# A change to a kernel

A Trainium2 kernel in Tile. Each change is traced through the code before it is run; then its result is given, and at the end why.

## The inputs

From the reference program:

~~~python
D_MODEL = 1024
BATCH = 1
SEQ = 4096
DEPTH = 1
HEAD_DIM = 64
MIX_WIDTH = D_MODEL
ATTN_WIDTH = MIX_WIDTH // 2
ATTN_Q_HEADS = ATTN_WIDTH // HEAD_DIM
ATTN_KV_HEADS = 2
KV_WIDTH = ATTN_KV_HEADS * HEAD_DIM
WINDOW = 128
ATTN_BLOCK = 128
RWKV_WIDTH = MIX_WIDTH // 4
RWKV_HEADS = RWKV_WIDTH // HEAD_DIM
DECAY_LORA = 64
ICLR_LORA = 64
RWKV_LN_EPS = 64e-5
GLA_VAL_WIDTH = MIX_WIDTH // 4
GLA_HEADS = 4
GLA_VAL_DIM = GLA_VAL_WIDTH // GLA_HEADS
GLA_KEY_WIDTH = GLA_VAL_WIDTH // 2
GLA_KEY_DIM = GLA_KEY_WIDTH // GLA_HEADS
GLA_GATE_LORA = 16
GLA_GATE_NORMALIZER = 16.0
GLA_CHUNK = 64
IN_SPLITS = (ATTN_WIDTH, KV_WIDTH, KV_WIDTH, ATTN_WIDTH,
             3 * RWKV_WIDTH, RWKV_WIDTH,
             GLA_KEY_WIDTH, GLA_KEY_WIDTH, GLA_VAL_WIDTH, GLA_VAL_WIDTH)
IN_WIDTH = 2 * ATTN_WIDTH + 2 * KV_WIDTH + 4 * RWKV_WIDTH + 2 * GLA_KEY_WIDTH + 2 * GLA_VAL_WIDTH
NORM_EPS = 1e-6
kernel_name = "hybrid_swa_rwkv7_gla_parallel_heads"
~~~

The reference program's inputs, by name, type and shape:

~~~text
x: float32 [1, 4096, 1024]
c: float32 [1, 1024]
ada_w: float32 [1, 1024, 3072]
ada_b: float32 [1, 3072]
norm_pre: float32 [1, 1024]
norm_post: float32 [1, 1024]
w_in: float32 [1, 1024, 3072]
w_out: float32 [1, 1024, 1024]
attn_sinks: float32 [1, 8]
rwkv_mu_rkv: float32 [1, 768]
rwkv_mu_w: float32 [1, 1024]
rwkv_mu_a: float32 [1, 1024]
rwkv_w0: float32 [1, 256]
rwkv_w1: float32 [1, 1024, 64]
rwkv_w2: float32 [1, 64, 256]
rwkv_a0: float32 [1, 256]
rwkv_a1: float32 [1, 1024, 64]
rwkv_a2: float32 [1, 64, 256]
rwkv_k_k: float32 [1, 256]
rwkv_k_a: float32 [1, 256]
rwkv_r_k: float32 [1, 4, 64]
rwkv_ln_w: float32 [1, 256]
rwkv_ln_b: float32 [1, 256]
gla_gk1: float32 [1, 1024, 16]
gla_gk2: float32 [1, 16, 128]
gla_gk_b: float32 [1, 128]
gla_norm_w: float32 [1, 64]
~~~

## The kernel

This version passes the check below. Parts that the changes do not touch are left out, as marked.

~~~python
import itertools
import math
from contextlib import ExitStack
import numpy as np
import concourse.bass as bass
import concourse.tile as tile
from concourse import mybir
from concourse._compat import with_exitstack
F16 = mybir.dt.float16
F32 = mybir.dt.float32
BF16 = mybir.dt.bfloat16
I32 = mybir.dt.int32
# ... lines 13 to 17 left out
P = 128
D = 1024
T = 4096
NT = 256
NS = T // NT
KD = D // P
HD = 64
# ... lines 25 to 34 left out
LANES = ((0.06, 1.04e-3, VL), (0.02, 1.0e-3, AL), (0.1, 2.3e-3, 0.0), (0.0, 1e-3 / 2.4, PL), (0.05, 0.0, 2.0))
SIZE = {F16: 2, BF16: 2, F32: 4, I32: 4}
ENGINES = ("PE", "DVE", "Activation", "Pool", "SP")
HOP_FROM = {"PE": 0.037, "DVE": 0.034, "Activation": 0.034, "Pool": 0.06, "SP": 0.6}
HOP_INTO = {"PE": 0.02, "Pool": 0.04, "SP": 0.03}
# ... lines 40 to 42 left out
    def tile(self, shape, dt, bufs=None, **kw):
        t = self.pool.tile(shape, dt, **kw) if bufs is None else self.pool.tile(shape, dt, bufs=bufs, **kw)
        self.held[t.tensor.name] = self.bufs if bufs is None else bufs
        self.home[t.tensor.name] = self
        self.names.append(t.tensor.name)
        return t
class Step:
    __slots__ = ("ins", "eng", "occ", "lat", "table", "array", "bytes", "half", "rank", "needs", "turn", "start", "end", "then", "joint")
class Order:
# ... lines 52 to 57 left out
    def region(self, ap):
# ... lines 59 to 67 left out
        if key not in self.masks:
            at = np.zeros(1, np.int64) + key[0]
            for s, n in key[1]:
                at = (at[:, None] + s * np.arange(n)[None, :]).reshape(-1)
# ... lines 72 to 79 left out
        st.ins, st.eng, st.table, st.array, st.bytes, st.then = r.ins, str(eng.engine).split(".")[-1], None, None, 0, []
        st.joint = self.joint
        st.half, st.rank = None, len(self.steps) + self.lag
# ... lines 83 to 187 left out
    def pin(self):
# ... lines 189 to 207 left out
        cells, mode, table, pipe, half = [0.0] * 16, None, None, 0.0, {}
        last, count = {}, 0
        while count < len(steps):
            e = min((e for e in ENGINES if ready[e]), key=lambda e: max(free[e], min(ready[e].values())))
            now = max(free[e], min(ready[e].values())) + 1e-9
            at = sorted((k for k, t in ready[e].items() if t <= now), key=lambda k: (steps[k].rank, k))
            k = at[0]
            if e == "PE" and mode is not None and steps[k].array[0] != mode:
                same = [q for q in at if steps[q].array[0] == mode]
                wait = max(now - ready[e][q] for q in at if steps[q].array[0] != mode)
# ... lines 218 to 220 left out
            for k in bursts.get(k, [k]):
                st, t = steps[k], max(first, free[e])
                if e == "PE":
                    m, at, passes, took, issue = st.array
# ... lines 225 to 247 left out
                for q in st.then:
                    to, h = steps[q], head[q]
                    left[h] -= 1
                    at = t if k in to.turn else 0.0
                    if k in to.needs and e != to.eng:
                        at = max(at, st.end + HOP_FROM[e] + HOP_INTO.get(to.eng, 0.0))
                    elif k in to.needs and (e == "SP" or e != "PE" and to.needs[k]):
                        at = max(at, st.end + (0.05 if e == "SP" else 0.03))
# ... lines 256 to 259 left out
class Model:
# ... lines 261 to 267 left out
    def bank(self, tag):
# ... lines 269 to 274 left out
class Lane:
# ... lines 276 to 278 left out
    def __getattr__(self, name):
        f = getattr(self.eng, name)
        def call(*args, **kw):
# ... lines 282 to 309 left out
            else:
                at = 0
# ... lines 312 to 315 left out
                else:
                    at = len(self.busy)
# ... lines 318 to 339 left out
def hybrid_kernel(ctx, tc, x, vecs, rows, adaw, w1, wl, w2, wo, w2aug, a2, gk2, cst, ctr, ctg, abias, out):
    nc = tc.nc
    model = Model(tc)
    V = Lane(model, nc.vector, *LANES[0])
    S = Lane(model, nc.scalar, *LANES[1])
    G = Lane(model, nc.gpsimd, *LANES[2])
    PE = Lane(model, nc.tensor, *LANES[3], serial=True)
    SP = Lane(model, nc.sync, *LANES[4])
    def pool_of(at, name, bufs=1, **kw):
        return model.order.pool(at.enter_context(tc.tile_pool(name=name, bufs=bufs, **kw)), bufs)
# ... lines 350 to 374 left out
        V.tensor_single_scalar(e, ss.bitcast(I32), 23, op=ALU.logical_shift_right)
        V.tensor_single_scalar(e, e, 1, op=ALU.add)
        V.tensor_single_scalar(e, e, 1, op=ALU.logical_shift_right)
        e2 = st.tile([P, 1], I32, tag="p2f", name="p2f")
        V.tensor_scalar(e2, e, -1, 204, op0=ALU.mult, op1=ALU.add)
        V.tensor_single_scalar(sc.bitcast(I32), e2, 23, op=ALU.logical_shift_left)
        V.tensor_single_scalar(e, e, 50, op=ALU.add)
        V.tensor_single_scalar(inv.bitcast(I32), e, 23, op=ALU.logical_shift_left)
# ... lines 383 to 407 left out
        V.scalar_tensor_tensor(lo, s32, sc, hi, op0=ALU.mult, op1=ALU.subtract)
    ps = pool_of(ctx, "ps", 1, space=PSUM)
    def pst(tag, name, bufs=1):
        t = ps.tile([P, 512], F32, tag=tag, name=name, bufs=bufs)
        model.take(tag, bufs, t.tensor.name)
        return t
# ... lines 414 to 417 left out
    def mq(name):
        return pst("mq", name)
# ... lines 420 to 423 left out
    def t_x(name="xt"):
        return sp_.tile([P, 2, D], F32, tag="xt", name=name, bufs=1)
    def t_A(shape, name, dt=F32):
        return sp_.tile(shape, dt, tag="AT", name=name, bufs=2)
# ... lines 428 to 448 left out
    E = [dict() for _ in range(NS)]
# ... lines 450 to 453 left out
    done = set()
# ... lines 455 to 487 left out
    V.tensor_single_scalar(scol, scol, 0.5, op=ALU.mult)
    def gla_values(hT, W, vg, a, pv):
        if W["gv"][0].shape[-1] == 272:
            yield from proj_tok(pv[:, :272], W["gv"], 0, 272, hT, a * P)
        else:
            yield from proj_tok(pv[:, :256], W["gv"], 0, 256, hT, a * P)
            yield from proj_tok(pv[:, 256:272], W["gk1"], 0, 16, hT, a * P)
# ... lines 495 to 511 left out
    def gla_norm(osb, osq):
        S.activation(osq, osb, AF.Square)
        og = st.tile([P, 8], F32, tag="og", name="og")
        V.tensor_reduce(og, osq.rearrange("p a (h n) -> p (a h) n", n=HD), axis=AX.X, op=ALU.add)
        V.tensor_scalar(og, og, 1.0 / HD, 1e-5, op0=ALU.mult, op1=ALU.add)
        orr = st.tile([P, 8], F32, tag="orr", name="orr")
        rsqrt(orr, og, 8)
        o3 = osb.rearrange("p a (h n) -> p (a h) n", n=HD)
        V.tensor_tensor(o3, o3, orr.rearrange("p (g o) -> p g o", o=1).to_broadcast([P, 8, HD]), op=ALU.mult)
    def gla_mix(osb, dst, ot):
        for a in range(2):
            for b in range(2):
                PE.transpose(ot[:, b * NT + a * P : b * NT + (a + 1) * P], osb[:, a, b * P : (b + 1) * P], ident)
        S.activation(dst.rearrange("p b n -> p (b n)"), ot, AF.Identity, scale=vcol("gnw"))
# ... lines 526 to 536 left out
    with ExitStack() as p1:
        wk1 = [pool_of(p1, f"work1{n}", 1) for n in "abcd"]
        pp = pool_of(p1, "c1p", 1)
        order = (("hf", "gl", "b1", "zs", "gw", "cgc", "bl", "gk1s", "zl0", "zl1", "zl2", "ch", "cl", "cs"),
                 ("zb0", "zb1", "zb2", "ta", "ep", "em", "b2", "KB"),
                 ("qg", "kg", "egp", "egm", "vg", "c2", "kt", "cd", "em0"))
        def wt(shape, name, bufs=1, dt=F32, tag=None):
            tag = tag or name
            n = next((n for n, tags in enumerate(order) if tag in tags), 3)
            return wk1[n].tile(shape, dt, tag=tag, name=name, bufs=bufs)
# ... lines 547 to 556 left out
        RING = ("RA", "UV", "KB", "RA", "AT", "AT", "AT", "AT")
        stc = itertools.count()
        atq = []
        def half_tile(tag=None):
            tag = tag or RING[next(stc) % len(RING)]
            if tag == "AT":
                if not atq:
                    t = t_A([P, 2, 1024], "stg")
# ... lines 565 to 571 stand in the diff
        nc.scalar.dma_start(rmask, cst[1])
        nc.scalar.dma_start(gmask, cst[2])
        CT = pp.tile([P, 130], F32, name="CT")
        nc.scalar.dma_start(CT, ctr)
        CTG = pp.tile([P, 129], F32, name="CTG")
        nc.scalar.dma_start(CTG, ctg)
        w2s = pp.tile([HD, 256], F32, name="w2s")
        nc.scalar.dma_start(w2s, w2aug[0:HD, :])
        w0s = pp.tile([HD, 256], F32, name="w0s")
        nc.scalar.dma_start(w0s, w2aug[HD : HD + 1, :].to_broadcast([HD, 256]))
        a2s = pp.tile([P, 256], F32, name="a2s")
# ... lines 583 to 585 left out
        tdelta = pp.tile([P, P], F32, name="tdelta")
        nc.scalar.dma_start(tdelta, cst[5])
        tmask = pp.tile([P, 32], F32, name="tmask")
# ... lines 589 to 591 left out
        def load_x(i):
            xt = t_x()
            SP.dma_start(xt, x[i * NT : (i + 1) * NT, :].rearrange("(a p) d -> p a d", p=P))
            E[i]["xt"] = xt
        Wt = {}
        gvh = wk1[0].tile([P, KD, 272], F16, name="gvh")
        gvl = wk1[0].tile([P, KD, 272], F16, name="gvl")
        for name in ("gv", "gk1", "L", "k", "r", "v", "gqk"):
            inv = cp.tile([P, 1], F32, name="iv" + name)
            Wt[name] = (gvh, gvl, inv) if name in ("gv", "gk1") else (wslot(name + "h"), wslot(name + "l"), inv)
# ... lines 602 to 608 left out
        def split_w(name, pieces, cols=slice(0, 256), plain=False):
            hi, lo, inv = Wt[name][0][:, :, cols], Wt[name][1][:, :, cols], Wt[name][2]
# ... lines 611 to 626 left out
        def finish_w(name):
            inv = Wt[name][2]
# ... lines 629 to 634 left out
            elif name == "gqk":
                V.tensor_single_scalar(gq_s, inv, 32.0 ** -0.5, op=ALU.mult)
            done.add(("W" + name, 0))
        gq_s = cp.tile([P, 1], F32, name="gq_s")
        mu_s = pp.tile([P, 6], F32, name="mu_s")
        mu_c = pp.tile([P, 6], F32, name="mu_c")
# ... lines 641 to 647 left out
        def early():
            yield from split_w("gv", gvp)
            yield from split_w("gk1", [(slice(0, KD), gks)], slice(256, 272))
            L32 = [(slice(4 * h, 4 * h + 4), half_tile(("BK", "UV")[h]).rearrange("p (k c) -> p k c", k=4)) for h in range(2)]
# ... lines 652 to 657 left out
            yield from split_w("L", L32)
        adp = pst("at", "adp")
# ... lines 660 to 697 left out
        V.tensor_scalar(gs, gs, hscale, None, op0=ALU.mult)
        V.tensor_scalar(sh, sh, hscale, None, op0=ALU.mult)
        for name in ("gv", "gk1", "L"):
            finish_w(name)
        late = [(name, w_pieces(n)) for name, n in (("k", 2), ("r", 3), ("v", 4), ("gqk", 1))]
        def stage_l(_):
            for name, p in late:
                yield from split_w(name, p)
                finish_w(name)
        lnb8 = pp.tile([P, 1], F32, name="lnb8")
        V.memset(lnb8, 8.0 * LN2)
        a0h = pp.tile([P, 2], F32, name="a0h")
        V.tensor_single_scalar(a0h, vcol("a0"), 0.5, op=ALU.mult)
        kkh = pp.tile([P, 2], F32, name="kkh")
        V.tensor_single_scalar(kkh, vcol("kk"), 0.5, op=ALU.mult)
        kah = pp.tile([P, 2], F32, name="kah")
        V.tensor_single_scalar(kah, vcol("ka"), 0.5, op=ALU.mult)
        kam = pp.tile([P, 2], F32, name="kam")
        V.tensor_scalar(kam, vcol("ka"), -0.5, 1.0, op0=ALU.mult, op1=ALU.add)
        lnx = pp.tile([P, 4], F32, name="lnx")
        for b in range(2):
            for hb in range(2):
                for n, nm in enumerate(("lnw", "lnb")):
                    V.tensor_copy(lnx[64 * b : 64 * b + 64, 2 * n + hb : 2 * n + hb + 1], vcol(nm, b)[64 * hb : 64 * hb + 64])
        Sst = [pp.tile([P, 2, HD], F32, name=f"Sst{j}") for j in range(2)]
        Gst = [pp.tile([P, 256], F32, name=f"Gst{j}") for j in range(2)]
# ... lines 724 to 730 stand in the diff
        for j in range(2):
            V.tensor_copy(w0p[j], w0s)
            V.tensor_tensor(w0s, w0s, w0p[j], op=ALU.subtract)
            V.tensor_scalar(w0p[j], w0p[j], ident[0:HD, j : j + 1], None, op0=ALU.mult)
        V.tensor_add(w0p[0], w0p[0], w0p[1])
        V.scalar_tensor_tensor(w0p[1], w0s, ident[0:HD, 2:3], w0p[0], op0=ALU.mult, op1=ALU.add)
        tfs = [pp.tile([P, 8, HD], F32, name=f"tf{j}") for j in range(2)]
        for j in range(2):
            G.memset(tfs[j], 0.0)
        td = pp.tile([P, 8, 32], F32, name="td")
        G.memset(td, 0.0)
        gmax = cp.tile([P, 1], F32, name="gmax")
        G.memset(gmax, 0.0)
        def wo_squares(h):
# ... lines 745 to 753 left out
            yield [sst, "mq"]
            sp = mq("wssp")
# ... lines 756 to 759 left out
        def wo_group(k, c):
            left, right = [wt([P, 256], "cs", 2) for _ in range(2)]
            for t, k8 in ((left, k), (right, 4 + k)):
                for h in range(2):
                    col = c * P + h * 512
                    at = (col // 256) * 2048 + k8 * 256 + col % 256
                    SP.dma_start(t[:, h * P : (h + 1) * P], wo[:, at : at + P])
# ... lines 767 to 860 left out
        def stage_a(i):
# ... lines 862 to 877 left out
            for a in range(2):
                V.tensor_scalar(xs[a], xs[a], rsx[:, a : a + 1], None, op0=ALU.mult)
                yield [xt, "tr"]
            hT = t_hT()
            e["hT"] = hT
            for kp in range(KD // 2):
                tag = "tr" if i else ("tr", "y", "sq", "tr")[kp]
                tp = pst(tag, "tp").rearrange("p (a n) -> p a n", a=2)
# ... lines 886 to 895 left out
                yield [hf, "tr"] if i else None
            SP.dma_start(hscr[i], hT.rearrange("p a k t -> p (a k t)"))
        def stage_p(i):
# ... lines 899 to 903 left out
            G.memset(vg[:, :, 272:273], 1.0)
            for a in range(2):
                yield ["pj"]
                yield from gla_values(hT, Wt, vg, a, pjt("pv"))
            done.add(("vg", i))
            yield [("WL", 0), Wt["L"][1], "pj"]
            lp = pjt("lp")
            for b in (1, 0):
                yield from proj(lp[:, b * NT : (b + 1) * NT], Wt["L"], b * P, P, hT)
            bl = wt([P, NT + 1], "bl", 2)
            e["bl"] = bl
            S.activation(bl[:, 1 : NT + 1], lp[:, NT : 2 * NT], AF.Identity, scale=Wt["L"][2])
            if i == 0:
                G.memset(bl[:, 0:1], 0.0)
            else:
                G.tensor_copy(bl[:, 0:1], E[i - 1]["bl"][:, NT : NT + 1])
            x1 = b1([P, NT], "x1")
            e["x1"] = x1
            V.scalar_tensor_tensor(x1, lp[:, 0:NT], Wt["L"][2], bl[:, 0:NT], op0=ALU.mult, op1=ALU.add)
            done.add(("x1", i))
# ... lines 924 to 926 left out
            for n, nm in ((1, "k"), (0, "r"), (2, "v")):
                zb[n] = wt([P, 2, NT + 1], f"zb{n}", 1)
                yield [("W" + nm, 0), Wt[nm][1], "pj"]
                zz = pjt("zz")
                for b in range(2):
                    yield from proj(zz[:, b * NT : (b + 1) * NT], Wt[nm], b * P, P, hT)
                zs = wt([P, 2, NT + 1], "zs", 2)
                if i == 0:
                    G.memset(zs[:, :, 0:1], 0.0)
                else:
                    G.tensor_copy(zs[:, :, 0:1], E[i - 1]["zl"][n])
# ... lines 938 to 945 left out
                G.tensor_copy(zl, zs[:, :, NT : NT + 1])
                done.add(("z" + nm, i))
                yield
            yield [("Wgqk", 0), Wt["gqk"][1], "pj"]
            gqk = pjt("gqk")
            for b in range(2):
                yield from proj(gqk[:, b * NT : (b + 1) * NT], Wt["gqk"], b * P, P, hT)
            yield [("w", i)]
            qg = wt([P, 2, P], "qg", 2)
            kg = wt([P, 2, P], "kg", 2)
            e["qg"], e["kg"] = qg, kg
            V.scalar_tensor_tensor(qg, gqk[:, 0:NT].rearrange("p (a n) -> p a n", a=2), gq_s, e["egp"][:, :, 1:129],
                                   op0=ALU.mult, op1=ALU.mult)
            V.scalar_tensor_tensor(kg, gqk[:, NT : 2 * NT].rearrange("p (a n) -> p a n", a=2), Wt["gqk"][2],
                                   e["egm"][:, :, 1:129], op0=ALU.mult, op1=ALU.mult)
        def stage_d(i):
# ... lines 962 to 967 left out
            yield from gla_gate(vg, b1([17, NT], "zlT"), b1([P, NT], "ga"), gl, mt)
# ... lines 969 to 988 left out
            S.activation(uw, x1[0:64, :], AF.Tanh)
            yield [uw, ("z", i - 1), "m", "tr"]
            wps, aps = mt("wps"), pst("tr", "aps")
            joint()
            for n in range(2):
                cols = slice(n * NT, n * NT + NT)
                for h, hs in enumerate(half):
                    PE.matmul(aps[hs, cols], a2s[64:128, n * P + 64 * h : n * P + 64 * h + 64], x1[64:128, :], start=True, stop=True)
                    PE.matmul(wps[hs, cols], one16, w0p[1], start=True, stop=False)
                    PE.matmul(wps[hs, cols], uw[:, n * P + 64 * h : n * P + 64 * h + 64], w2s, start=False, stop=True)
# ... lines 999 to 1006 left out
            yield [gw, "m", "tr"]
# ... lines 1008 to 1010 left out
            cw = [pst(tag, "cw")[:, 0:260] for tag in ("m", "tr")]
# ... lines 1012 to 1018 left out
                                      start=True, stop=True)
            joint(False)
            for c in range(2):
# ... lines 1022 to 1030 stand in the diff
            V.tensor_copy(em0, em[:, :, 0, 0:1])
        def head_sums(sq, name):
            half = (slice(0, 64), slice(64, 128))
            sums = [pst(tag, name)[:, 0:NT] for tag in ("mq", "at")]
            joint()
            for b in range(2):
                for h in range(2):
                    rows = half[h ^ b]
                    PE.matmul(sums[b][half[h]], ones[rows, 0:HD], sq[rows, b, :], start=True, stop=True)
            joint(False)
            return sums
        def stage_qa(i):
# ... lines 1043 to 1051 left out
                S.activation(sq[half[1 - h], 1, :], k_[half[h], 1, :], AF.Square, scale=vcol("kk", 1)[half[h]])
            yield [sq, "mq", "at"]
            rn = b2([P, 2, NT], "rn")
            for b, np_ in enumerate(head_sums(sq, "np")):
# ... lines 1056 to 1062 stand in the diff
            e["k2"] = k2
            for b in range(2):
# ... lines 1065 to 1071 stand in the diff
            ems_ = em.rearrange("p b c n -> p (b c) n")[:, :, 1:65]
            KBf = KB.rearrange("p b c s n -> p (b c) s n")
            RAf = RA.rearrange("p b c s n -> p (b c) s n")
            V.tensor_mul(KBf[:, :, 0, :], ch(k2), ems_)
# ... lines 1076 to 1079 left out
            V.scalar_tensor_tensor(RAf[:, :, 0, :], kn.rearrange("p b (c n) -> p (b c) n", n=HD), -2.0,
                                   ep.rearrange("p b c n -> p (b c) n")[:, :, 0:64], op0=ALU.mult, op1=ALU.mult)
            V.scalar_tensor_tensor(ta, ta, 1.0, kn, op0=ALU.add, op1=ALU.mult)
            V.tensor_mul(KBf[:, :, 1, :], ch(ta), ems_)
            yield [("zr", i)]
            yield [zb[0]]
            r_ = zb[0][:, :, 1 : NT + 1]
# ... lines 1087 to 1093 stand in the diff
                aps_ = [pst(tag, "atp").rearrange("p (a b n) -> p a b n", a=2, b=2) for tag in ("at", "mq")]
                joint()
                for c2 in range(2):
                    for b in range(2):
                        for s, hb in corners:
                            c = 2 * g + c2
                            PE.matmul(aps_[hb][half[hb ^ s], c2, b, :], KB[half[hb], b, c, s, :],
                                      RA[half[hb], b, c].rearrange("p s n -> p (s n)"), start=(c2 == 0 and b == 0),
# ... lines 1102 to 1108 stand in the diff
            adr = e["adr"] = dp.tile([2, 4, 8, 16, 16], F32, name="adr", tag="adr", bufs=2)
            for par in range(2):
                ub = 64 - 64 * par
# ... lines 1112 to 1118 stand in the diff
            AS = wt([P, 16, 16], "AS", 1)
            for sgp in range(2):
                SP.dma_start(AS[64 * sgp : 64 * sgp + 64], adr.rearrange("a b g s t -> (a b g) s t"))
            G.memset(AS.rearrange("p s t -> p (s t)")[:, 0:256:17], 1.0)
            TT = cs3([P, 8, 16], "TT")
            G.tensor_copy(TT.rearrange("p s t -> p (s t)"), tdelta)
# ... lines 1125 to 1134 left out
            for sgp in range(2):
                SP.dma_start(tdv[:, 8 * sgp : 8 * sgp + 8, :], TT[64 * sgp : 64 * sgp + 64])
            yield [("qc", i - 1)]
            ATm = E[i]["ATm"] = wt([P, 8, 32], "ATm", 1)
# ... lines 1139 to 1145 stand in the diff
                for I in range(4):
                    o = 16 * (I % 2)
# ... lines 1148 to 1169 stand in the diff
                    PE.matmul(Xq[sl, g * 32 : g * 32 + 32], Xs[sl, g, :], td[sl, g, :], start=True, stop=True)
            tc0 = cs1([P, 8, 32], "tc0")
            V.tensor_tensor(fl(tc0), Xq[:, :256], fl(td), op=ALU.add)
            T0 = cs1([P, 8, 32], "T0")
            V.transpose(fl(T0), fl(tc0))
            yield [("q2", i - 2)]
            tf = E[i]["tf"] = tfs[i % 2]
            for par in range(2):
# ... lines 1178 to 1197 stand in the diff
                    PE.matmul(X2[ub : ub + 32, g * 32 : g * 32 + 32], Xs[ub + 32 : ub + 64, g, :],
                              tc0[ub + 32 : ub + 64, g, :], start=True, stop=True)
            for par in range(2):
                ub = 64 - 64 * par
# ... lines 1202 to 1207 stand in the diff
            qb = [cs2([P, 4, P], "qb") for _ in range(2)]
# ... lines 1209 to 1223 stand in the diff
                        PE.matmul(gap[hp][hk], kg[sl, a, hk], qb[a][sl, 2 * hp : 2 * hp + 2, :].rearrange("p h n -> p (h n)"),
                                  start=True, stop=True)
                joint(False)
# ... lines 1227 to 1240 stand in the diff
                yield [Gc, qb[a], "at"]
                op_ = pst("at", "op")
                joint()
                for ht in half:
                    PE.matmul(op_[ht, :NT], qg[:, a, ht], Gc, start=True, stop=False)
                for h in range(4):
                    for ht in half:
                        PE.matmul(op_[ht, h * 64 : h * 64 + 64], qb[a][:, h, ht], vg[:, a, h * 64 : h * 64 + 64],
# ... lines 1249 to 1259 stand in the diff
            e = E[i]
            zb, k2 = e["zb"], e["k2"]
            r_, v_ = [zb[n][:, :, 1 : NT + 1] for n in (0, 2)]
# ... lines 1263 to 1268 left out
            UV = wt([P, 2, 4, 2, HD], "UV", 2)
            bon = wt([P, 2, NT], "bon", 2)
            e["UV"], e["bon"] = UV, bon
            yield [zb[2], "mq"]
            vp = mq("vp").rearrange("p (a b h n) -> p a b h n", a=2, b=2, h=2)
# ... lines 1274 to 1276 left out
            for hb in range(2):
                for par in range(2):
                    S.copy(UV[half[hb], hb, par:4:2], vp[half[par], :, :, hb, :])
            yield [sq, "mq", "at"]
# ... lines 1281 to 1290 stand in the diff
                kp_ = mq("kp").rearrange("p (c h n) -> p c h n", c=4, h=2)
                for c in range(4):
                    PE.transpose(kp_[:, c].rearrange("p h n -> p (h n)"), KB[:, b, c].rearrange("p s n -> p (s n)"), ident)
                S.copy(BK[:, 0, :, b, :], kp_[:, :, 0, :])
                for s in range(2):
                    S.copy(BK[half[1 - s], 1, :, b, :], kp_[half[s], :, 1, :])
        def stage_q2(i):
            e = E[i]
            yield [("qc", i), ("v", i)]
            UV, AT, RA, cd, em0, bon, tf = [e[n] for n in ("UV", "AT", "RA", "cd", "em0", "bon", "tf")]
            yield [tf, "sq"]
            ysb = wt([P, 8, HD], "ysb", 1)
            yp = pst("y", "yp").rearrange("p (c b n) -> p c b n", c=4, b=2)
            half = (slice(0, 64), slice(64, 128))
            heads = [(b, hb) for b in range(2) for hb in range(2)]
            for c in range(4):
                sidx = 4 * i + c
                Sc = Sst[sidx % 2]
                Sn = Sst[(sidx + 1) % 2]
                if c == 0 and i > 0:
                    V.tensor_tensor(Sc, Sc, em0.to_broadcast([P, 2, HD]), op=ALU.mult)
# ... lines 1312 to 1318 stand in the diff
                    PE.matmul(yp[half[hb], c, b, :], RA[half[hb], b, c, 1, :], Sc[half[hb], b, :],
                              start=(c == 0 and b == 0), stop=False)
                rs = wt([P, 2, HD], "rs", 2)
                V.tensor_copy(rs, rp)
                yield [rs, "sq"]
                up = pst("sq", "up")[:, 0:P].rearrange("p (b n) -> p b n", b=2)
                for b, hb in heads:
                    PE.matmul(up[half[1 - hb], b, :], tf[half[1 - hb], 2 * c + b, :], rs[half[1 - hb], b, :],
                              start=(b == 0), stop=(b == 1))
                for hb in range(2):
                    S.copy(UV[half[1 - hb], hb, c], up[half[1 - hb]])
                yield [UV, "sq", ("k", i)]
                BK = e["BK"]
                sp_ = pst("sq", "sp")[:, 0:P].rearrange("p (b n) -> p b n", b=2)
                for b, hb in heads:
                    PE.matmul(sp_[half[hb], b, :], BK[:, hb, c, b, :], UV[:, hb, c, b, :], start=(b == 0), stop=(b == 1))
                st_ = wt([P, 2, HD], "Ss", 1)
# ... lines 1336 to 1342 stand in the diff
            bst = st.tile([P, 8, 6], F32, tag="bst", name="bst")
            mv = st.tile([P, 8, 2], F32, tag="mv", name="mv")
            for g in range(8):
# ... lines 1346 to 1351 left out
            V.tensor_tensor(ysb, ysb, mv[:, :, 0].rearrange("p (g o) -> p g o", o=1).to_broadcast([P, 8, HD]), op=ALU.subtract)
            V.tensor_tensor(ysb, ysb, yr.rearrange("p (g o) -> p g o", o=1).to_broadcast([P, 8, HD]), op=ALU.mult)
            yield [ysb, "mq"]
            yt = mq("yt").rearrange("p (c h n) -> p c h n", c=4, h=2)
# ... lines 1356 to 1359 left out
            for b, hb in heads:
                S.activation(mix[half[hb], b].rearrange("p (c n) -> p c n", c=4), yt[half[b], :, hb, :], AF.Identity,
                             scale=lnx[half[b], hb : hb + 1], bias=lnx[half[b], 2 + hb : 3 + hb])
# ... lines 1363 to 1366 left out
        for i in range(NS):
            streams((0, "q2", stage_q2, i), (1, "k", stage_k, i), (2, "qc", stage_qc, i), (3, "qb", stage_qb, i),
# ... lines 1369 to 1371 left out
        (wka, wkb, wkc, wkd), c1p = wk1, pp
# ... lines 1373 to 1376 left out
    wg, w2k, w2q, pp, w2p, w2v, w2m, w2o, wb, wx = [pool2(*n) for n in (
# ... lines 1378 to 1380 left out
    def wt(shape, name, bufs=1, dt=F32):
        return pools[name].tile(shape, dt, tag=name, name=name, bufs=bufs)
# ... lines 1383 to 1388 left out
    ab = pp.tile([P, 8, 256], BF16, name="ab")
# ... lines 1390 to 1394 left out
    def stage_w(_):
        load_h(0)
        order = (2, 0, 1, 3, 4, 5, 6)
        got = {}
        for n in order:
            slot = wslot if n < 5 else lambda name: wg.tile([P, KD, 256], F16, name=name)
            got[n] = load_2(n, slot(f"q{n}h"), slot(f"q{n}l"))
            if n == 1:
                load_h(1)
        Wq.extend(got[n] for n in range(7))
        a32 = t_A([P, 8, 256], "a32")
# ... lines 1406 to 1415 left out
    F = [dict() for _ in range(NS)]
# ... lines 1417 to 1424 left out
    def load_h(i):
        if i < NS and "hT" not in F[i]:
            F[i]["hT"] = t_hT()
            SP.dma_start(F[i]["hT"].rearrange("p a k t -> p (a k t)"), hscr[i])
    def qkv(i):
        yield [("s", i - 2)]
        f = F[i]
        load_h(i)
# ... lines 1433 to 1438 left out
        if i > 0:
            G.tensor_copy(kT[:, :, :, 0:P], F[i - 1]["kT"][:, :, :, NT : NT + P])
        yield ["pj"]
        kp = pjt("kp")
        yield from proj(kp[:, :NT], Wq[2], 0, P, hT)
        model.order.urgent = URGENT
        for kv in range(2):
            sl = lohi[kv]
            for o in lohi:
                S.activation(kT[o, kv, 0, P:], kp[sl, :NT], AF.Identity, scale=kq_s[sl])
            for o in lohi:
                V.scalar_tensor_tensor(kT[o, kv, 1, P:], kp[sl, :NT], kq_s[sl], kT[sl, kv, 0, P:],
                                       op0=ALU.mult, op1=ALU.subtract)
        model.order.urgent = 0
        for n in range(2):
            yield ["pj"]
            qp = pjt("qp")
            for b in range(2):
                yield from proj(qp[:, b * NT : (b + 1) * NT], Wq[n], b * P, P, hT)
# ... lines 1458 to 1464 left out
        yield ["mq"]
        vp = mq("vp")
        for a in range(2):
            yield from proj_tok(vp[:, a * P : (a + 1) * P], Wq[2], P, P, hT, a * P)
        model.order.urgent = URGENT
        S.activation(vt_.rearrange("p a n -> p (a n)"), vp[:, :NT], AF.Identity, scale=Wq[2][2])
        model.order.urgent = 0
        SP.dma_start(vscr[i].rearrange("(a p) c -> p a c", p=P), vt_)
        for a in range(2):
# ... lines 1474 to 1485 stand in the diff
                yield from proj(gp_[:, b * NT : (b + 1) * NT], Wq[3 + n], b * P, P, f["hT"])
            av = ag[:, 2 * n : 2 * n + 2, :].rearrange("p b n -> p (b n)")
            model.order.urgent = URGENT
# ... lines 1489 to 1495 stand in the diff
        q, kT, v4 = f["q"], f["kT"], f["v"]
        yield [q, kT, "at", "sq"]
        vblk = [F[i - 1]["v"][1] if i > 0 else None, *v4]
        mx = f["mx"] = wt([P, 4, NT], "mxa", 3)
        for a in range(2):
# ... lines 1501 to 1504 left out
            for jp in range(2):
                for kv in range(2):
                    sc = pst(("at", "sq")[kv], "sc").rearrange("p (j n) -> p j n", j=2)
# ... lines 1508 to 1516 left out
                if jp == 0:
                    yield ["at", "sq"]
# ... lines 1519 to 1545 left out
            tags = ("tr", "m", "y", "mq")
            yield [*pT, *v4, *tags]
            ov = [pst(tag, "ovp")[:, 0:P].rearrange("p (j n) -> p j n", j=4) for tag in tags]
# ... lines 1549 to 1562 left out
            yield ["at", "sq"]
    def block(i, n):
        f = F[i]
# ... lines 1566 to 1570 left out
    def stage_m(i):
        yield [("s", i), ("gates", i), ("split", i - 1), ("qkv", min(i + 1, NS - 1) if i >= NS - 2 else -1)]
        f = F[i]
        ag, half = f["ag"], [f["mx"], wt([P, 4, NT], "mxb", 1) if i < NS - 2 else
# ... lines 1575 to 1600 left out
        V.tensor_tensor(s1, a21, a22, op=ALU.add)
        V.tensor_tensor(a21, a11, a21, op=ALU.subtract)
        yield [msc, ("op3", i - 1)]
        block(i, 0)
        V.tensor_tensor(a11, s1, a11, op=ALU.subtract)
        yield [("op4", i - 1)]
        block(i, 1)
        V.tensor_tensor(a12, a12, a11, op=ALU.subtract)
# ... lines 1609 to 1617 left out
    def outp(i):
# ... lines 1619 to 1625 left out
        def product(po, n):
# ... lines 1627 to 1639 left out
            done.add((f"op{n}", i))
            if n + len(blocks) < 7:
                block(i, n + len(blocks))
            if n + len(blocks) == 6:
                done.add(("split", i))
        def full(n):
            yield ["pj"]
            po = pjt("op")
            yield from product(po, n)
            f["po"] = po
        def add(to, z):
            model.order.urgent = URGENT
            V.tensor_tensor(to, f["po"], z, op=ALU.add)
            model.order.urgent = 0
        (y11, y12), (y21, y22) = [[y[:, c1], y[:, c2]] for y in yv]
        yield from full(0)
# ... lines 1656 to 1658 left out
        yield from full(1)
        add(y11, y21)
        yield from full(2)
        add(y21, y21)
        yield from full(3)
        add(y12, y21)
        yield from full(4)
        add(y22, y12)
        add(y21, y21)
        yield from full(5)
        add(y21, y21)
        norm(i, 1, yv[1], x2[:, 0:D])
        if i < NS - 1:
# ... lines 1672 to 1674 left out
        yield from full(6)
        add(y12, y12)
        norm(i, 0, yv[0], x2[:, 0:D] if i < NS - 1 else x2[:, D : 2 * D])
        done.add(("o", i))
    def norm(i, a, yv, xt):
        oi = F[i]["oi"]
# ... lines 1681 to 1686 left out
        V.scalar_tensor_tensor(yv, yv, ry, gn, op0=ALU.mult, op1=ALU.mult)
        V.tensor_add(yv, yv, xt)
        SP.dma_start(out[i * NT + a * P : i * NT + (a + 1) * P, :], yv)
    def stage_p2(i):
        yield [("p2", i - 1)]
        load_h(i + 1)
        if i + 1 < NS and "q" not in F[i + 1]:
            yield from qkv(i + 1)
        if i == NS - 2:
# ... lines 1696 to 1700 left out
        if i < NS - 2 and i + 1 < NS and "ag" not in F[i + 1]:
            yield from gates(i + 1)
        load_h(i + 2)
        if i > 0:
            yield from outp(i - 1)
        if i + 1 < NS and "ag" not in F[i + 1]:
            yield from gates(i + 1)
        if i == NS - 1:
# ... lines 1709 to 1716 stand in the diff
    emit()
    streams((1, "first", stage_first, None))
    emit()
# ... lines 1720 to 1741 left out
    pA, pB, pM, pY = pjt("fpA"), pjt("fpB"), mt("fpM"), pst("y", "fpY")
    finv = st.tile([P, 1], F32, tag="finv", name="finv")
    with tc.If(flag == 0):
        for n, name in ((0, "gv"), (1, "gqk")):
            load_w(*fw[n], finv, fh32, src=w1src(n), sp=pM)
        load_w(fgk[:, 0], fgk[:, 1], finv, fgs, src=w1src(5), sp=pM)
        Wf = {"gv": (*fw[0], Wt["gv"][2]), "gqk": (*fw[1], Wt["gqk"][2]),
              "gk1": (fgk[:, 0], fgk[:, 1], Wt["gk1"][2])}
        fst, qz = fs[:, 0:NT], fs[:, NT : NT + P]
        G.memset(fs, 0.0)
        with tc.For_i(0, NS, 1) as iv:
            SP.dma_start(fh.rearrange("p a k t -> p (a k t)"), hscr[bass.ds(iv, 1)].rearrange("o p n -> p (o n)"))
            G.memset(vg[:, :, 272:273], 1.0)
            for a in range(2):
                run(gla_values(fh, Wf, vg, a, pA))
            run(gla_gate(vg, fz[0:17, 0, :], fz[:, 1, :], fg[:, 0, :], {"zp": pM, "gp": pB}.get))
# ... lines 1758 to 1761 left out
            for b in range(2):
                run(proj(pB[:, b * NT : (b + 1) * NT], Wf["gqk"], b * P, P, fh))
            S.activation(qk[:, 0, :], pB[:, 0:NT], AF.Identity, scale=gq_s)
            S.activation(qk[:, 1, :], pB[:, NT : 2 * NT], AF.Identity, scale=Wf["gqk"][2])
            osb = ofs[:, 0:512].rearrange("p (a n) -> p a n", a=2)
            oh, tmp = fo[:, 0, 0:P], fo[:, 1, :]
            for a in range(2):
# ... lines 1769 to 1776 left out
                S.copy(osb[:, a, :], pY[:, :NT])
            mixf = ofs[:, 512:1024].rearrange("p (a n) -> p a n", a=2)
            gla_norm(osb, fo)
            gla_mix(osb, mixf, pB)
# ... lines 1781 to 1805 left out
    for sl in range(8):
# ... lines 1807 to 1826 left out
def _layout(inp):
# ... lines 1828 to 1846 left out
    aq, ak, av, ag, rkv, rg, gq, gk, gv, gg = [w[:, o[n] : o[n + 1]] for n in range(10)]
# ... lines 1848 to 1875 left out
~~~

## The check

Each version is built for the chip and then run in the instruction-level simulator with its race detector on. The run must end, and the outputs must be finite and agree with the reference within bounds. A version can fail by a data race, a semaphore race, a deadlock, NaN or inf, wrong values, a read of memory that it has not written, or a refusal by the build. The simulator fills memory that was never written with NaN and refuses most reads of bytes that still belong to an earlier tile. Tile gives a tile its slot at its first write; tiles of one tag take their slots in the order in which the code first writes them, while other ready work may be reordered; a deadlock over slots is found when the kernel is built.

## Change 1, to the kernel above

~~~diff
--- before.py
+++ after.py
@@ -565,7 +565,7 @@
                     atq.extend(t[:, a, :] for a in range(2))
                 t = atq.pop(0)
             else:
-                t = wt([P, 1024], "stg" + tag, 2 if tag in ("RA", "UV") else 1, tag=tag)
+                t = wt([P, 1024], "stg" + tag, {"RA": 3, "UV": 2, "BK": 2}.get(tag, 1), tag=tag)
             return t
         rmask = pp.tile([P, P], F32, name="rmask")
         gmask = pp.tile([P, P], F32, name="gmask")
@@ -724,7 +724,7 @@
         for j in range(2):
             G.memset(Sst[j], 0.0)
             G.memset(Gst[j], 0.0)
-        uw = pp.tile([HD, NT], F32, name="uw")
+        uw = w0s
         w0p = [pp.tile([HD, 256], BF16, name=f"w0p{j}") for j in range(2)]
         one16 = pp.tile([HD, HD], BF16, name="one16")
         V.memset(one16, 1.0)
@@ -1022,9 +1022,9 @@
                 for t, sg in ((ep, 1.0), (em, -1.0)):
                     S.activation(t.rearrange("p b (a c) n -> p c (b a) n", c=2)[:, c], cw[c].rearrange("p (g n) -> p g n", g=4),
                                  AF.Exp, scale=sg)
-            yield [("q2", i - 2)]
-            cd = wt([P, 2, 4], "cd", 2)
-            em0 = wt([P, 2, 1], "em0", 2)
+            yield [("q2", i - (2 if i < NS - 1 else 3))]
+            cd = wt([P, 2, 4], "cd", 3)
+            em0 = wt([P, 2, 1], "em0", 3)
             e["cd"], e["em0"] = cd, em0
             V.tensor_mul(cd[:, :, 0:3], ep[:, :, 0:3, 64], em[:, :, 1:4, 0])
             V.tensor_copy(cd[:, :, 3:4], ep[:, :, 3, 64:65])
@@ -1056,7 +1056,7 @@
                 V.tensor_scalar(rn[:, b, :], np_, 1e-24, 65536.0, op0=ALU.max, op1=ALU.mult)
             S.activation(rn, rn, AF.Ln)
             S.activation(rn, rn, AF.Exp, scale=-0.5, bias=lnb8)
-            yield [("w", i), ("q2", i - 2), ("v", i - 1), ("k", i - 1)]
+            yield [("w", i), ("q2", i - (2 if i < NS - 1 else 3)), ("v", i - 1), ("k", i - 1)]
             ta, ep, em = e["ta"], e["ep"], e["em"]
             yield [ta]
             k2 = b2([P, 2, NT], "k2")
@@ -1065,7 +1065,7 @@
                 S.activation(k2[:, b, :], ta[:, b, :], AF.Identity, scale=kah[:, b : b + 1], bias=kam[:, b : b + 1])
             V.tensor_mul(k2, k2, k_)
             KB = wt([P, 2, 4, 2, HD], "KB", 1)
-            RA = wt([P, 2, 4, 2, HD], "RA", 2)
+            RA = wt([P, 2, 4, 2, HD], "RA", 3)
             e["KB"], e["RA"] = KB, RA
             def ch(t):
                 return t.rearrange("p b (c n) -> p (b c) n", n=HD)
@@ -1087,7 +1087,12 @@
             V.tensor_mul(RA[:, :, :, 1, :], r_.rearrange("p b (c n) -> p b c n", n=HD), ep[:, :, :, 1:65])
             done.add(("z", i))
             yield [KB, RA, "at", "mq"]
-            AT = t_A([P, 2, 4, 2, P], "AT")
+            if i < NS - 1:
+                AT = t_A([P, 2, 4, 2, P], "AT")
+                AT = [AT[:, hb] for hb in range(2)]
+            else:
+                AT = [w.rearrange("p k c -> p (k c)").bitcast(F32).rearrange("p (c b n) -> p c b n", c=4, b=2)
+                      for w in Wt["gqk"][0:2]]
             e["AT"] = AT
             corners = ((0, 0), (0, 1), (1, 0), (1, 1))
             for g in range(2):
@@ -1102,7 +1107,7 @@
                                       stop=(c2 == 1 and b == 1))
                 joint(False)
                 for hb in range(2):
-                    V.tensor_tensor(AT[:, hb, 2 * g : 2 * g + 2], aps_[hb],
+                    V.tensor_tensor(AT[hb][:, 2 * g : 2 * g + 2], aps_[hb],
                                     rmask.rearrange("p (a b n) -> p a b n", a=1, b=1).to_broadcast([P, 2, 2, P]),
                                     op=ALU.mult)
                 yield ["at", "mq"]
@@ -1112,7 +1117,7 @@
                 for I in range(4):
                     SP.dma_start(
                         adr[par, I].rearrange("g s t -> s g t"),
-                        AT[ub + 16 * I : ub + 16 * I + 16, par, :, :, 16 * I : 16 * I + 16].rearrange("p c b t -> p (c b) t"))
+                        AT[par][ub + 16 * I : ub + 16 * I + 16, :, :, 16 * I : 16 * I + 16].rearrange("p c b t -> p (c b) t"))
         def stage_qb(i):
             yield [("qa", i), ("qb", i - 1)]
             adr, AT = E[i]["adr"], E[i]["AT"]
@@ -1139,7 +1144,7 @@
             for par in range(2):
                 for J in range(2):
                     sl = slice(64 - 64 * par + 32 * J, 96 - 64 * par + 32 * J)
-                    G.tensor_tensor(ATm[sl], AT[sl, par, :, :, 32 * J : 32 * J + 32].rearrange("p c b t -> p (c b) t"),
+                    G.tensor_tensor(ATm[sl], AT[par][sl, :, :, 32 * J : 32 * J + 32].rearrange("p c b t -> p (c b) t"),
                                     tmask[sl].rearrange("p (o t) -> p o t", o=1).to_broadcast([32, 8, 32]), op=ALU.mult)
             for par in range(2):
                 ub = 64 - 64 * par
@@ -1148,22 +1153,25 @@
                     SP.dma_start(td[ub + 16 * I : ub + 16 * I + 16, :, o : o + 16], tdr[par, I].rearrange("g s t -> s g t"))
         def stage_qc(i):
             yield [("qb", i), ("qc", i - 1)]
+            bank = "mq" if i < NS - 2 else "m"
+            def mb(name):
+                return pst(bank, name)
             AT, ATm = E[i]["AT"], E[i]["ATm"]
             yield [td]
             def fl(t):
                 return t.rearrange("p g t -> p (g t)")
             D0 = cs1([P, 8, 32], "D0")
             V.transpose(fl(D0), fl(td))
-            yield [D0, ATm, "mq"]
-            Xp = mq("Xp")
+            yield [D0, ATm, bank]
+            Xp = mb("Xp")
             for g in range(8):
                 for sg in range(4):
                     sl = slice(32 * sg, 32 * sg + 32)
                     PE.matmul(Xp[sl, g * 32 : g * 32 + 32], ATm[sl, g, :], D0[sl, g, :], start=True, stop=True)
             Xs = cs1([P, 8, 32], "Xs")
             V.tensor_copy(fl(Xs), Xp[:, :256])
-            yield [Xs, "mq"]
-            Xq = mq("Xq")
+            yield [Xs, bank]
+            Xq = mb("Xq")
             for g in range(8):
                 for sg in range(4):
                     sl = slice(32 * sg, 32 * sg + 32)
@@ -1178,20 +1186,20 @@
                 for J in range(2):
                     sl = slice(64 - 64 * par + 32 * J, 96 - 64 * par + 32 * J)
                     G.tensor_copy(tf[sl, :, 32 * J : 32 * J + 32], tc0[sl])
-            yield [T0, "mq"]
-            Xp = mq("Xp")
+            yield [T0, bank]
+            Xp = mb("Xp")
             for g in range(8):
                 for par in range(2):
                     ub = 64 - 64 * par
                     PE.matmul(Xp[ub + 32 : ub + 64, g * 32 : g * 32 + 32],
-                              AT[ub : ub + 32, par, g // 2, g % 2, 32:64], T0[ub : ub + 32, g, :],
+                              AT[par][ub : ub + 32, g // 2, g % 2, 32:64], T0[ub : ub + 32, g, :],
                               start=True, stop=True)
             Xs = cs1([P, 8, 32], "Xs")
             for par in range(2):
                 ub = 64 - 64 * par
                 V.tensor_copy(Xs[ub + 32 : ub + 64].rearrange("p g t -> p (g t)"), Xp[ub + 32 : ub + 64, :256])
-            yield [Xs, "mq"]
-            X2 = mq("X2")
+            yield [Xs, bank]
+            X2 = mb("X2")
             for g in range(8):
                 for par in range(2):
                     ub = 64 - 64 * par
@@ -1202,6 +1210,9 @@
                 V.tensor_copy(tf[ub : ub + 32, :, 32:64], X2[ub : ub + 32, :256].rearrange("p (g t) -> p g t", g=8))
         def stage_r(i):
             e = E[i]
+            bank = "mq" if i < 14 else "tr"
+            def mb(name):
+                return pst(bank, name)
             yield [("p", i), ("r", i - 1)]
             qg, kg, vg, egp, egm = e["qg"], e["kg"], e["vg"], e["egp"], e["egm"]
             half = (slice(0, 64), slice(64, 128))
@@ -1209,15 +1220,15 @@
             for a in range(2):
                 G.tensor_tensor(qb[a], qg[:, a, :].rearrange("p (o n) -> p o n", o=1).to_broadcast([P, 4, P]),
                                 bdm.rearrange("p (h n) -> p h n", h=4)[:, :, 0:1].to_broadcast([P, 4, P]), op=ALU.mult)
-            yield [kg, "mq"]
-            ktp = mq("ktp")
+            yield [kg, bank]
+            ktp = mb("ktp")
             for a in range(2):
                 PE.transpose(ktp[:, a * P : (a + 1) * P], kg[:, a, :], ident)
             kt = wt([P, 2, P], "kt", 1)
             S.copy(kt.rearrange("p a n -> p (a n)"), ktp[:, :NT])
             for a in range(2):
-                yield [qb[a], "at", "mq"]
-                gap = [pst(tag, "gap")[:, 0:NT] for tag in ("at", "mq")]
+                yield [qb[a], "at", bank]
+                gap = [pst(tag, "gap")[:, 0:NT] for tag in ("at", bank)]
                 joint()
                 for hk in half:
                     for hp, sl in enumerate(half):
@@ -1227,14 +1238,14 @@
                 for hp in range(2):
                     V.tensor_tensor(qb[a][:, 2 * hp : 2 * hp + 2, :], gap[hp].rearrange("p (h n) -> p h n", h=2),
                                     gmask.rearrange("p (o n) -> p o n", o=1).to_broadcast([P, 2, P]), op=ALU.mult)
-            yield [kt, "mq"]
+            yield [kt, bank]
             osb = wt([P, 2, NT], "osb", 1)
             for a in range(2):
                 gidx = 2 * i + a
                 Gc, Gn = Gst[gidx % 2], Gst[(gidx + 1) % 2]
                 if gidx > 0:
                     V.tensor_scalar(Gc, Gc, egm[:, a, 0:1], None, op0=ALU.mult)
-                kvp = mq("kvp")
+                kvp = mb("kvp")
                 PE.matmul(kvp[:, :NT], kt[:, a, :], vg[:, a, 0:256], start=True, stop=True)
                 V.tensor_tensor(Gn, kvp[:, :NT], Gc, op=ALU.add)
                 V.scalar_tensor_tensor(Gn, Gn, egp[:, a, 128:129], bdm, op0=ALU.mult, op1=ALU.mult)
@@ -1249,11 +1260,11 @@
                                   start=False, stop=(h == 3))
                 joint(False)
                 S.copy(osb[:, a, :], op_[:, :NT])
-                yield [Gn, "mq"]
+                yield [Gn, bank]
             osq = cs2([P, 2, NT], "osq")
             gla_norm(osb, osq)
-            yield [osb, "mq"]
-            gla_mix(osb, osb, mq("ot"))
+            yield [osb, bank]
+            gla_mix(osb, osb, mb("ot"))
             SP.dma_start(mscr[i][:, 2 * NT : 4 * NT], osb.rearrange("p b n -> p (b n)"))
         def stage_v(i):
             yield [("zv", i), ("z", i), ("v", i - 1), ("q2", i - 2)]
@@ -1281,10 +1292,10 @@
             for b, bp in enumerate(head_sums(sq, "bp")):
                 V.tensor_mul(bon[:, b, :], bp, v_[:, b, :])
         def stage_k(i):
-            yield [("q2", i - 1), ("z", i)]
+            yield [("q2", i - (1 if i < NS - 2 else 2)), ("z", i)]
             e = E[i]
             KB = e["KB"]
-            BK = e["BK"] = wt([P, 2, 4, 2, HD], "BK", 1)
+            BK = e["BK"] = wt([P, 2, 4, 2, HD], "BK", 2)
             half = (slice(0, 64), slice(64, 128))
             for b in range(2):
                 yield [KB, "mq"]
@@ -1312,7 +1323,7 @@
                     yield [Sc, "sq"]
                 rp = pst("sq", "rp")[:, 0:P].rearrange("p (b n) -> p b n", b=2)
                 for b, hb in heads:
-                    PE.matmul(rp[half[1 - hb], b, :], AT[half[hb], hb, c, b, 0:64], UV[half[hb], hb, c, b, :],
+                    PE.matmul(rp[half[1 - hb], b, :], AT[hb][half[hb], c, b, 0:64], UV[half[hb], hb, c, b, :],
                               start=(b == 0), stop=False)
                 for b, hb in heads:
                     PE.matmul(rp[half[1 - hb], b, :], RA[half[hb], b, c, 0, :], Sc[half[hb], b, :], start=False, stop=(b == 1))
@@ -1336,7 +1347,7 @@
                 V.tensor_tensor(st_, sp_, Sc, op=ALU.add)
                 V.tensor_tensor(Sn, st_, cd[:, :, c : c + 1].to_broadcast([P, 2, HD]), op=ALU.mult)
                 for b, hb in heads:
-                    PE.matmul(yp[half[hb], c, b, :], AT[:, hb, c, b, 64:128], UV[:, hb, c, b, :], start=False,
+                    PE.matmul(yp[half[hb], c, b, :], AT[hb][:, c, b, 64:128], UV[:, hb, c, b, :], start=False,
                               stop=(c == 3 and b == 1))
                 yield [Sn, "sq"]
             S.copy(ysb, yp.rearrange("p c b n -> p (c b) n"))
@@ -1474,12 +1485,13 @@
             for g in range(4):
                 SP.dma_start(v4[a][32 * g : 32 * g + 32], vscr[i, a * P : (a + 1) * P].rearrange("(s k) c -> k s c", k=32))
         done.add(("qkv", i))
-    def gates(i):
+    def gates(i, part=range(4)):
         yield [("og", i - 2)]
         f = F[i]
-        ag = F[i - 2]["ag"] if i > 1 else t_A([P, 8, NT], "ag") if i else t_x("ag").rearrange("p a (k c) -> p (a k) c", c=NT)
+        ag = f["ag"] if "ag" in f else F[i - 2]["ag"] if i > 1 else t_A([P, 8, NT], "ag") if i else t_x("ag").rearrange(
+            "p a (k c) -> p (a k) c", c=NT)
         f["ag"] = ag
-        for n in range(4):
+        for n in part:
             yield ["pj"]
             gp_ = pjt("gp")
             for b in range(2):
@@ -1489,7 +1501,8 @@
             S.activation(av, gp_, AF.Tanh, scale=g_h[n])
             V.scalar_tensor_tensor(av, av, 1.0, gp_, op0=ALU.add, op1=ALU.mult)
             model.order.urgent = 0
-        done.add(("gates", i))
+        if n == part[-1] == 1 or i > 1:
+            done.add(("gates", i))
     def stage_s(i):
         yield [("qkv", i), ("s", i - 1), ("split", i - 3)]
         f = F[i]
@@ -1709,8 +1722,11 @@
             yield from outp(i)
     def stage_first(_):
         yield from qkv(0)
-        yield from gates(0)
+        yield from gates(0, (0, 2, 3))
         yield from qkv(1)
+        yield from gates(0, (1,))
+        load_h(2)
+        yield from gates(1, (0, 2, 3, 1))
     model.shared = False
     flag_tile()
     streams((0, "w2", stage_w, None))
~~~

### Trace

**1. The diff, hunk by hunk.**
- half_tile: staging bufs become RA 3, UV 2, BK 2.
- `uw = w0s`: a [64,256] F32 tile takes the role of the [64,256] F32 `uw`.
- stage_d: `cd`, `em0` go from 2 to 3 bufs; the wait is q2(i-3) at i=15.
- stage_qa: same wait change; RA 3 bufs; AT becomes a list, and at i=15 it lies in `Wt["gqk"][0:2]`. Two users of AT are reindexed.
- stage_qb: the GpSimd read is reindexed.
- stage_qc: bank "m" replaces "mq" for i=14, 15.
- stage_r: bank "tr" replaces "mq" for i=14, 15.
- stage_k: wait q2(i-2) for i=14, 15; BK 2 bufs.
- stage_q2: AT reindexed.
- gates: a `part` argument and a conditional done mark.
- stage_first: gates(0) is split, then load_h(2) and gates(1) are added.

**2. Is `w0s` dead before `uw` is written?** Its last printed read is `V.scalar_tensor_tensor(w0p[1], w0s, ident[0:HD, 2:3], w0p[0], ...)`, in the setup. The first new write is `S.activation(uw, x1[0:64, :], AF.Tanh)` in stage_d(0). It covers all 64 rows and all 256 columns before `uw[:, n*P + 64*h ...]` is a stationary operand. The bias matmul reads `w0p[1]`, not `w0s`. The same tile carries the dependency, so Tile orders the overwrite after the read. Closed.

**3. Three slots with a distance of three.** At i=15, `cd`, `em0` and RA reuse the slot of i=12, whose last reader is q2(12); the wait is `("q2", 12)`. At i=14 the wait is still q2(12) and the slot is that of 11. RA staging shares the tag with the same count, 3, so `bufs` does not differ between calls. `tf` keeps two buffers: tf(15) = tfs[1] was tf(13), and the writes still stand behind `yield [("q2", i - 2)]` in stage_qc. `adr` keeps bufs=2; adr(13) was read in qb(13). No write here gets in front of an emitted reader.

**4. BK.** k(13) waits q2(12), k(14) waits q2(12), k(15) waits q2(13). With two slots BK(14) takes the slot of BK(12) and BK(15) that of BK(13). q2(14) fetches `e["BK"]` after `("k", i)`, by its own entry. KB stays at one slot, and qa(15) still waits ("k", 14), whose transposes are KB(14)'s last reads apart from qa's own. In stage_k the lower-half and upper-half copies fill BK as before. Closed.

**5. Shape of the borrowed AT.** The code writes `split_w` on columns 0:256 with KD = 8. That gives 2048 F16 per partition, 4096 bytes, 1024 F32 after `bitcast(F32)`; c=4, b=2 leaves n=128. So `AT[hb]` is [128,4,2,128], as `t_A(...)[:, hb]` is for the others. `wslot` itself is left out; the sibling `wg.tile([P, KD, 256], F16)` has this shape. The write `AT[hb][:, 2*g:2*g+2]` for g=0,1 covers all of c, on all 128 partitions, with a [128,2,2,128] source. In the readers, `AT[par][sl,...].rearrange("p c b t -> p (c b) t")` merges strides 256 and 128, which is regular. Matmul operands stay SBUF F32 with partition starts 0 and 64. GpSimd reads SBUF only. Legal.

**6. Are the gqk weights dead when AT(15) is written?** The last reader is stage_p(15): `proj(gqk[...], Wt["gqk"], b * P, P, hT)`. Printed order there: k, r, v, then gqk, then `yield [("w", i)]`. Stage_qa(15) waits for ("w",15), q2(12), v(14), k(14), later ("zr",15), and then writes AT after the mask matmuls. No printed wait names ("p",15) or the gqk product. Should qa emit AT first, the gqk product would take attention scores as weights, and qg and kg of the last tile would be wrong but finite. Does anything push qa back? After zr, stage_p has one v projection and one gqk projection left; qa has the RA multiply, the `[KB, RA, "at", "mq"]` yield, 16 matmuls and then the mask multiply. Both then depend on the emission model. The head of stage_qa (1043 to 1051) and the rest of the stream list are left out, so a wait there cannot be excluded or assumed. This remains an open risk, not a shown failure. Where gqk is emitted first, the overwrite is a tracked write after read on the same tile.

**7. Later use of those slots.** The fallback takes only `Wt["gqk"][2]` and loads `fw` anew. Phase 2 loads in order 2,0,1,3,4. If slots follow allocation order L, k, r, v, gqk, then q4 lands on gqk's slots and waits for q2(15). Wq[4] is needed by gates n=1, which now runs last: parts (0,2,3), then (1,). This needs no earlier step to wait on q4. No cycle appears.

**8. Bank "m" in stage_qc.** Xp, Xq, Xp, X2 are each allocated, written and evacuated before the next yield: Xs, tc0, Xs and the copies to `tf`. Stage_d(15) may be live on "m": `wps, aps` are obtained after a yield on "m","tr". Do they stay unread across another yield? The lines that read them (999 to 1006) are left out before `yield [gw, "m", "tr"]`, which asks for both banks again. `cw` is allocated after that yield, and its Exp reads precede the next printed yield. Since "m" has one buffer and stage_d reuses it, each tile must have been evacuated by then. Different tiles of one tag are slot-ordered, so no PSUM conflict arises. gla_gate's interior is left out.

**9. Bank "tr" in stage_r.** ktp is read by `S.copy` in its segment; `gap` pairs "at" with "tr", two banks, and both are read by `V.tensor_tensor` before yielding. kvp is consumed by Gn before `yield [Gc, qb[a], "at"]`. ot is consumed inside gla_mix. Each bank therefore turns over without holding across a yield. r(13) on "mq" and r(14) on "tr" are separated by ("r", i-1).

**10. gates and its marks.** gates(0,(0,2,3)): n ends at 3, `3 == 3 == 1` is false, and i is 0, so no mark. gates(0,(1,)) marks. gates(1,(0,2,3,1)) ends with n = 1 and marks. For i>1, `range(4)` ends at 3 and `i > 1` marks. All four parts of ag(0) are written before stage_m(0) passes ("gates",0); the second call takes `f["ag"]`. stage_p2(0) sees "ag" in F[1] and skips gates(1), so nothing is doubled.

**11. load_h(2) and ag(1).** hT(0)'s last reader, gates(0,(1,)), is emitted before `load_h(2)`, so even two hT slots would not cycle. hT(1) is read by gates(1) after, and load_h(3) comes in p2(1). ag(1) takes an AT-tag slot after a32; the earlier holders are AT(13) and AT(14), both finished by q2. The first-write order stays consistent.

**12. Space.** RA adds 4 KiB, BK adds 4 KiB, `uw` gives back 1 KiB, and cd/em0 add tens of bytes. The total cannot be formed.

**13. Weighing.** No printed line closes into a failure. The riskiest new access is the write of AT(15) over the gqk weights. The nearest printed closings are `yield [("w", i), ...]` in qa and the tile's own tracking, which hold if the gqk product is emitted first; otherwise wrong values follow. Space and a held "m" tile come next. The forecast is a pass, with wrong values as the main alternative.

Verdict before the run: it passes the check (chance of passing: 69 in 100).

### Result

The version produced NaN or inf.

~~~text
NonfiniteError: the PE array's copy of I-18044's weights has 92 nan elements, 0.5615234375%
~~~

## Trying a fix

Step 6 found this. 92 of 128 x 128 weights are 0.5615%; a gqk projection block has that size. Most likely I-18044 reads F32 scores of `AT` at i=15 as F16, whose low halves can encode NaN. The mask writes must follow the mark ("p", 15).

~~~diff
--- before.py
+++ after.py
@@ -1087,4 +1087,6 @@
             V.tensor_mul(RA[:, :, :, 1, :], r_.rearrange("p b (c n) -> p b c n", n=HD), ep[:, :, :, 1:65])
             done.add(("z", i))
+            if i == NS - 1:
+                yield [("p", i)]
             yield [KB, RA, "at", "mq"]
             if i < NS - 1:
~~~

`stage_r` already waits for the mark ("p", i), so it exists, and it stands behind both gqk projections. The overwrite then becomes a tracked write after read. No printed line of `stage_p` after that point needs `stage_qa` of the same index: its last wait, ("w", 15), has been met by then. Left are a wait in an omitted line and a later fault in the borrowed banks or the final weight slots. Chance of passing: 77 in 100.

The patched version passed the check.

The pass bears out that AT(15) was written before the gqk product was emitted; it does not show which tensor I-18044 loaded, which the try called likely, and the patched version was not run on a chip. The patch cures the fault and keeps the whole change. The line that sets ("p", i) is not printed; that it stands after both gqk projections is read from the wait in `stage_r`, which uses `qg` and `kg` right after it. On that reading the patch asks slightly more emission order than needed: ("p", 15) also waits for the emission of the `qg` and `kg` writes.

## Why change 1 failed

Tile keeps a dependency in the order in which the accesses are emitted. When two streams of one `emit()` touch one tile, only a mark set after the last read of the old contents can fix that order. The other marks for which stage_qa waits do not cover the gqk product.

Before the change AT(15) was a tile of its own from `t_A`, so the weights were never overwritten in this phase and the product could be emitted at any point. The code decides this. A chip would run the same order and be harmed, since the operands are wrong in any case.

The trace in hindsight. Step 6 reached the place and quoted the right product, but erred once and stopped short once. It called the result "wrong but finite" without putting F32 scores through the `bitcast` that step 5 had just counted: read as F16, low halves can be NaN. It then left the order as "an open risk", although it had itself noted that the v and gqk projections are still left after zr and that no printed wait names the gqk product. That is a missing order on a buffer which no tile slot guards, since the borrow allocates nothing and Tile follows whatever order is emitted.

Step 13 then said "No printed line closes into a failure" and offered the tile's tracking as a closing line, on the condition that the product is emitted first; tracking keeps whichever order was emitted and cannot choose the right one. The wait on `("w", i)` in stage_qa, also offered there, does not help: that mark comes from `stage_d`, which does not wait for the gqk product, so the mark does not show that the product has been emitted. The wait on ("p", 15) in the patched version does show it. The run of the patched version showed no second fault; of the trace's other worries, space and the borrowed banks, none stopped it.

To carry over. When a change borrows a live tile instead of allocating one, find the mark set after the old contents' last read and check that the borrower waits for it, or for a mark that can only follow it; Tile's tracking only keeps the emitted order. If the dtype is reinterpreted, ask what the bits mean to a late reader.
